# A change to a kernel

A Trainium2 kernel in raw Bass. Each change is traced through the code before it is run; then its result is given, and at the end why.

## The inputs

From the reference program:

~~~python
D_MODEL = 1024
BATCH = 1
SEQ = 1024
DEPTH = 1
DEC_BATCH = 1
DEC_SEQ = 64
PAST_LEN = 256
CHUNK = 64
MIX_WIDTH = D_MODEL
RWKV_WIDTH = MIX_WIDTH // 2
RWKV_HEAD = 64
RWKV_HEADS = RWKV_WIDTH // RWKV_HEAD
DECAY_LORA = 32
AAA_LORA = 32
GATE_LORA = 64
GLA_WIDTH = MIX_WIDTH - RWKV_WIDTH
GLA_HEADS = 4
GLA_DV = GLA_WIDTH // GLA_HEADS
GLA_DK = GLA_DV // 2
GLA_KEY_WIDTH = GLA_HEADS * GLA_DK
GLA_GATE_RANK = 16
GLA_TAU = 16.0
RWKV_PROJ = 3 * RWKV_WIDTH + DECAY_LORA + AAA_LORA + GATE_LORA
GLA_PROJ = 2 * GLA_KEY_WIDTH + GLA_WIDTH + GLA_GATE_RANK + GLA_WIDTH
IN_PROJ = RWKV_PROJ + GLA_PROJ
N_GROUPS = 4
EXPERTS_PER_GROUP = 4
N_EXPERTS = N_GROUPS * EXPERTS_PER_GROUP
TOP_K = 2
D_EXPERT = 512
RMS_EPS = 1e-6
LNX_EPS = 64e-5
kernel_name = "rwkv7_gla_hier_moe_streaming_step"
~~~

The reference program's inputs, by name, type and shape:

~~~text
x_prompt: float32 [1, 1024, 1024]
x_sample: float32 [1, 64, 1024]
c_prompt: float32 [1, 1024]
c_sample: float32 [1, 1024]
state_rwkv_shift: float32 [1, 1, 1664]
state_rwkv_wkv: float32 [1, 1, 8, 64, 64]
state_gla_kv: float32 [1, 1, 4, 64, 128]
w_ada: float32 [1, 1024, 6144]
b_ada: float32 [1, 6144]
norm1_g: float32 [1, 1024]
norm2_g: float32 [1, 1024]
w_in: float32 [1, 1024, 3216]
mu_shift: float32 [1, 1664]
w0: float32 [1, 512]
w_decay_up: float32 [1, 32, 512]
a0: float32 [1, 512]
w_a_up: float32 [1, 32, 512]
w_g_up: float32 [1, 64, 512]
k_k: float32 [1, 512]
k_a: float32 [1, 512]
r_k: float32 [1, 8, 64]
lnx_w: float32 [1, 512]
lnx_b: float32 [1, 512]
w_gla_gate_up: float32 [1, 16, 256]
b_gla_gate: float32 [1, 256]
gla_norm_g: float32 [1, 512]
w_out: float32 [1, 1024, 1024]
w_router_group: float32 [1, 1024, 4]
b_router_group: float32 [1, 4]
w_router_expert: float32 [1, 1024, 16]
b_router_expert: float32 [1, 16]
w_expert_gate: float32 [1, 16, 1024, 512]
w_expert_up: float32 [1, 16, 1024, 512]
w_expert_down: float32 [1, 16, 512, 1024]
w_ada_final: float32 [1024, 2048]
b_ada_final: float32 [2048]
normf_g: float32 [1024]
~~~

## The kernel

This version passes the check below. Parts that the changes do not touch are left out, as marked.

~~~python
from contextlib import ExitStack
import concourse.bass as bass
from concourse import mybir
F32 = mybir.dt.float32
I32 = mybir.dt.int32
U32 = mybir.dt.uint32
ALU = mybir.AluOpType
ACT = mybir.ActivationFunctionType
AX_X = mybir.AxisListType.X
P = 128
D = 1024
KT = D // P
SEQ = 1024
DEC = 64
T = SEQ + DEC
NP = SEQ // P
NT = NP + 1
# ... lines 18 to 32 left out
for _name, _n in (("mu", 13), ("w0", 4), ("a0", 4), ("kk", 4), ("ka", 4), ("rk", 4), ("lw", 4), ("lb", 4),
# ... lines 34 to 53 left out
        banks = ctx.enter_context(nc.psum_tensor("banks", [P, 8 * 512], F32))
        psum = [banks[:, 512 * i:512 * i + 512] for i in range(8)]
        c = {
            "ident": sb("ident", [P, P]), "ones": sb("ones", [P, P]), "headones": sb("headones", [P, P]),
            "after": sb("after", [P, P]),
# ... lines 59 to 93 left out
def modulation_block(nc, a, d, c, psum):
    with nc.cleanup_on_exit(), ExitStack() as ctx:
# ... lines 96 to 159 left out
        def _(sp):
# ... lines 161 to 170 left out
            for name, src in (("mu", a["mu_shift"]), ("w0", a["w0"]), ("a0", a["a0"]), ("kk", a["k_k"]),
# ... lines 172 to 194 left out
        def _(pool):
# ... lines 196 to 205 left out
            nc.gpsimd.affine_select(out=c["ident"][:, :], in_=c["ones"][:, :], pattern=[[1, P]], compare_op=ALU.is_equal,
                                    fill=0.0, base=0, channel_multiplier=-1).then_inc(ident_made, 1)
            nc.gpsimd.affine_select(out=c["after"][:, :], in_=c["ones"][:, :], pattern=[[1, P]], compare_op=ALU.is_gt,
                                    fill=0.0, base=0, channel_multiplier=-1).then_inc(ident_made, 1)
            nc.gpsimd.affine_select(out=c["upto"][:, :], in_=c["ones"][:, :], pattern=[[1, P]], compare_op=ALU.is_ge,
                                    fill=0.0, base=0, channel_multiplier=-1).then_inc(ident_made, 1)
# ... lines 212 to 297 left out
        def _(dve):
# ... lines 299 to 313 left out
            for half in range(2):
                q = slice(64 * half, 64 * half + 64)
# ... lines 316 to 320 left out
            for half in range(2):
                q = slice(64 * half, 64 * half + 64)
# ... lines 323 to 345 left out
def projection_block(nc, a, d, c, banks):
    with nc.cleanup_on_exit(), ExitStack() as ctx:
# ... lines 348 to 378 left out
        def of_bank(first, i, rows=P):
            three = banks[0:rows, 512 * first:512 * first + 1536].rearrange("p (c t) -> p c t", c=3)
# ... lines 381 to 459 left out
        def out_of(first, i, rows=P):
            lo, hi = CHUNKS[i]
            return banks[0:rows, 512 * (first + i):512 * (first + i) + hi - lo]
# ... lines 463 to 532 left out
        def _(act):
# ... lines 534 to 543 left out
            def take(n, src, done, index):
                need(act, sg(n + "_mixed"), done * 2)
                unpack(n, src, sg(n + "_read"))
                nc.scalar.copy(raw[n][:, SEQ + 1:SEQ + 2], sh[:, index]).then_inc(sg(n + "_before"), 1)
# ... lines 548 to 554 left out
            def features(j):
# ... lines 556 to 570 left out
                take("k", B, j, bass.ds(4 + j, 1))
# ... lines 572 to 585 left out
                take("r", A, j, bass.ds(j, 1))
# ... lines 587 to 591 left out
                take("v", A, j, bass.ds(8 + j, 1))
# ... lines 593 to 637 left out
        def _(dve):
# ... lines 639 to 645 left out
            def token_mix(n, dst, mu, done, index, step):
# ... lines 647 to 652 left out
                nc.vector.scalar_tensor_tensor(dst[:, X1], df[:, X1], mu, r[:, 1:SEQ + 1], ALU.mult, ALU.add).then_inc(sg(done), 1)
                nc.vector.scalar_tensor_tensor(dst[:, X2], df[:, X2], mu, r[:, SEQ + 2:], ALU.mult, ALU.add).then_inc(sg(done), 1)
# ... lines 655 to 669 left out
            token_mix("v", kk, par[:, PC["mu"] + 12:PC["mu"] + 13], "lora_mixed", slice(12, 13), 0)
            dve.wait_ge(sg("lora_made"), 3)
            def features(j):
# ... lines 673 to 685 left out
                token_mix("k", mix["k"], col("mu", j + 4), "k_mixed", bass.ds(4 + j, 1), 3 * j + 1)
# ... lines 687 to 692 left out
                token_mix("r", mix["r"], col("mu", j), "r_mixed", bass.ds(j, 1), 3 * j + 2)
# ... lines 694 to 721 left out
                token_mix("v", mix["v"], col("mu", j + 8), "v_mixed", bass.ds(8 + j, 1), 3 * j + 3)
# ... lines 723 to 770 left out
def recurrence_block(nc, a, o, d, c, psum):
    with nc.cleanup_on_exit(), ExitStack() as ctx:
# ... lines 773 to 781 left out
        MT, RBT, RKT = [sb(n, [P, 2, 512]) for n in ("MT", "RBT", "RKT")]
# ... lines 783 to 787 left out
        ATT, tB, tK, tV, tGV, Gn, SA = [sb(n, [P, 512]) for n in ("ATT", "tB", "tK", "tV", "tGV", "Gn", "SA")]
        tKI = sb("tKI", [P, 256])
        S, Ss = sb("S", [P, NJ, 64]), sb("Ss", [P, NJ, P])
# ... lines 791 to 807 left out
        def w(eng, name, value):
            need(eng, sg(name), value)
# ... lines 810 to 835 left out
        def _(sp):
            def store(n, m):
                w(sp, "x1_made", 2 * (n + 1))
# ... lines 839 to 841 left out
            def load_feats(n, u, m):
                before = reg(sp, n - 1)
                for name in ("O_done", "Y_done", "yg_made", "yr_made"):
# ... lines 845 to 848 left out
            def load_x(n, m):
                w(sp, "x1_made", 2 * n)
# ... lines 851 to 859 left out
                sp.dma_start(rbias[:, 0:NG], a["b_router_group"].to_broadcast([P, NG])).then_inc(sg("router_loaded"), 16)
                sp.dma_start(rbias[:, NG:], a["b_router_expert"].to_broadcast([P, NE])).then_inc(sg("router_loaded"), 16)
                sp.dma_start(state_in[0:64, :].rearrange("v (h k) -> v h k", h=8), a["state_rwkv_wkv"].rearrange("l b h v k -> v (l b h) k")).then_inc(sg("state_loaded"), 16)
                gla_in = a["state_gla_kv"].rearrange("l b (p q) k v -> q k (l b p) v", q=2)
                for q in range(2):
                    sp.dma_start(gin[64 * q:64 * q + 64, :, :], gla_in[q]).then_inc(sg("state_loaded"), 16)
            load_feats(0, 0, P)
            load_x(0, P)
            constants()
            load_feats(1, 1, P)
            with sp.Fori(1, 4) as k:
                for u in range(2):
                    load_feats(2 * k + u, u, P)
                    load_x(2 * k + u - 1, P)
                    store(2 * k + u - 2, P)
            load_feats(8, 0, DEC)
            load_x(7, P)
            store(6, P)
            load_x(8, DEC)
            store(7, P)
            store(8, DEC)
            for i, (wkv_out, gla_out) in enumerate(((o[3], o[4]), (o[6], o[7]))):
                sp.wait_ge(sg("wkv_turned"), i + 1)
                sp.dma_start(wkv_out.rearrange("l b h v k -> v (l b h) k"), wkv[0:64, i, :].rearrange("v (h k) -> v h k", h=8)).then_inc(sg("states_out"), 16)
                sp.wait_ge(sg("G_kept"), i + 1)
                g_out = gla_out.rearrange("l b (p q) k v -> q k (l b p) v", q=2)
                for q in range(2):
                    sp.dma_start(g_out[q], gkeep[64 * q:64 * q + 64, i, :, :]).then_inc(sg("states_out"), 16)
            sp.wait_ge(sg("states_out"), 96)
            sp.wait_ge(sg("x1_stored"), 145)
            sp.wait_ge(sg("h2_stored"), 145)
        @block.tensor
        def _(pe):
            def turn(bank, src, m, n1, name):
                for j in range(src.shape[1]):
                    mm = pe.transpose(bank[0:m, j * P:(j + 1) * P], src[:, j, 0:m], ident[:, :])
                mm.then_inc(sg(name), 1)
            def scores(banks_, lhs, rhs, m, name):
                for i in range(4):
                    for g in range(2):
                        j, q = head(2 * i + g)
                        mm = pe.matmul(banks_[g][0:m, i * P:i * P + m], lhs[q, j, 0:m], rhs[q, j, 0:m], start=True, stop=True)
                        if i == 3:
                            mm.then_inc(sg(f"{name}{g}_done"), 1)
            FIRST, SECOND = slice(0, 64), slice(64, P)
            def ready(*waits):
                waits = [(sg(name), reg(pe, value)) for name, value in waits]
                pe.wait_ge(sg("eps_made"), 2)
                for s_, value in waits:
                    need(pe, s_, value)
            def by_halves(bank, lhs, rhs, m, done):
                for i in range(4):
                    for q in halves(m):
                        mm = pe.matmul(bank[q, 64 * i:64 * i + 64], lhs[q, i, :], rhs[q, i, :], start=True, stop=True)
                mm.then_inc(done, 1)
            def back(n0, nm, m):
                def mu():
                    w(pe, "Y_read", n0)
# ... lines 918 to 936 stand in the diff
                        for q in range(4 * part, 4 * part + 4):
                            mm = pe.matmul(psum[6 + half][0:m, :], yT[:, q, 0:m], w_out[:, q, 512 * half:512 * half + 512],
                                           start=q == 0, stop=q == KT - 1)
                        if part == 1:
                            mm.then_inc(sg(f"wo{half}_done"), 1)
# ... lines 942 to 950 stand in the diff
                        for q in range(4):
                            mm = pe.transpose(b_[:, q * P:q * P + m], h2[0:m, (4 * half + q) * P:(4 * half + q + 1) * P], ident[0:m, 0:m])
                        mm.then_inc(sg(f"ht{half}_done"), 1)
                    return run
                def rt():
                    w(pe, "ht0_read", n0)
                    w(pe, "ht1_read", n0)
                    pe.wait_ge(sg("router_loaded"), 64)
                    for q in range(KT):
                        mm = pe.matmul(psum[7][0:m, 0:NG + NE], h2T[:, q, 0:m], wr[:, q, :], start=q == 0, stop=q == KT - 1)
                    mm.then_inc(sg("rt_done"), 1)
                return {"mu": mu, "gvar": gvar, "var": var, "wo0a": wo(0, 0), "wo0b": wo(0, 1), "wo1a": wo(1, 0), "wo1b": wo(1, 1), "ht0": ht(0), "ht1": ht(1), "rt": rt}
            def first_level(n, u, m, n1):
                F = feats[u]
                def start():
                    w(pe, f"feats{u}_loaded", 24 * (n + 2 - u))
                    w(pe, "TI1_made", 6 * n)
                    w(pe, "TTx1_made", 3 * n)
                    scores(psum[4:6], F[:, F_B:F_B + NJ, :], F[:, F_A:F_A + NJ, :], m, "LT")
                def swap():
                    for g in range(2):
                        w(pe, f"M0{g}_made", n1)
                        pe.matmul(psum[4 + g][0:m, 0:128], c["swap"][0:m, 0:m], M0[0:m, g, :, 1::2], start=True, stop=True).then_inc(sg(f"M0{g}_turned"), 1)
                return start, swap
            def product(n, k, g, m):
                ready((f"TI{g}_made", 6 * n + k), (f"LTm{g}_made", 5 * n + k), (f"XX{g}_made", 6 * n + k - 1))
                by_halves(psum[g], LTm[:, k % 3, g, :, :], TI[:, g, :, :], m, sg(f"X{g}_done"))
            def front(n, u, m, n0, n1, n2, m_next):
                F = feats[u]
                fA, fB, fK, fR, fV = [F[:, f:f + NJ, :] for f in (F_A, F_B, F_K, F_R, F_V)]
                fQD, fKI, fGV = F[:, F_QD:F_QD + 2, :], F[:, F_KI:F_KI + 2, :], F[:, F_GV:F_GV + 4, :]
                back.n1 = n1
                back.xx = 6 * n + (6 if m == P else 5)
                bk = back(n0, None, P) if not (isinstance(n, int) and n == 0) else {}
                start, swap = first_level(n + 1, 1 - u, m_next, n2) if m_next else (None, None)
                def filler(name):
                    if name in bk:
                        bk[name]()
                    elif name == "TB":
                        w(pe, "SA_read", n0)
                        turn(psum[6], fB, m, n1, "TB_done")
                    elif name == "TV":
                        w(pe, "TB_read", n1)
                        turn(psum[6], fV, m, n1, "TV_done")
                    elif name == "TK":
# ... lines 996 to 1031 stand in the diff
                            filler(name)
                for k in range(1, 6):
                    if k > 1:
                        for g in range(2):
                            product(n, k, g, m)
                    fillers(k, 0)
                    for g in range(2):
                        if k == 1:
                            ready(*((("S_made", n0), ("O_read", n0)) if g == 0 else ()))
                        ready((f"XX{g}_made", 6 * n + k), (f"TT{g}_made", 6 * n + k))
                        if k < 5 or m == P:
                            by_halves(psum[2 + 2 * g], TT[:, g, :, :], XX[:, k, g, :, :], m if k < 5 else 64, sg(f"Y{g}_done"))
                        by_halves(psum[3 + 2 * g], XX[:, k, g, :, :], TT[:, g, :, :], m, sg(f"YT{g}_done"))
                    fillers(k, 1)
                if m == P:
                    for g in range(2):
                        ready((f"TI{g}_made", 6 * n + 6), (f"XX{g}_made", 6 * n + 5))
                        for i in range(4):
                            mm = pe.matmul(psum[g][SECOND, 64 * i:64 * i + 64], LTo[:, g, i, :], TI[FIRST, g, i, :], start=True, stop=True)
                        mm.then_inc(sg(f"X{g}_done"), 1)
                    for g in range(2):
                        ready((f"XX{g}_made", 6 * n + 6), (f"TT{g}_made", 6 * n + 6))
                        for i in range(4):
                            mm = pe.matmul(psum[3 + 2 * g][FIRST, 64 * i:64 * i + 64], XX[SECOND, 0, g, i, :], TT[SECOND, g, i, :], start=True, stop=True)
                        mm.then_inc(sg(f"YT{g}_done"), 1)
                w(pe, "TGV_read", n1)
                w(pe, "TKI_read", n1)
                w(pe, "TI0_made", 6 * n + (6 if m == P else 5))
                for hh in range(4):
                    j, q = head(hh)
                    mm = pe.matmul(psum[2][q, j * P:(j + 1) * P], tKI[0:m, hh * 64:hh * 64 + 64], tGV[0:m, hh * P:(hh + 1) * P], start=True, stop=True)
                mm.then_inc(sg("U_done"), 1)
                w(pe, "Ss_made", 2 * n + 2)
# ... lines 1065 to 1070 stand in the diff
                    if h % 2 == 0:
                        pe.matmul(psum[6][0:m, P * j:P * j + P], fA[:, j, 0:m], Ss[:, j, :], start=True, stop=False)
                    mm = pe.matmul(psum[6][0:m, 64 * h:64 * h + 64], MT[0:m, g, i * P:i * P + m], tV[0:m, 64 * h:64 * h + 64], start=False, stop=g == 1)
                mm.then_inc(sg("G_done"), 1)
                if m_next:
                    start()
                for name in ("ht0", "ht1"):
                    if name in bk:
                        bk[name]()
                def gla_rows(heads):
                    for hh in heads:
                        j, q = head(hh)
                        pe.matmul(psum[3][:, hh * P:hh * P + m], Gs[:, hh, :], fQD[:, j, 0:m], start=True, stop=False)
                        mm = pe.matmul(psum[3][:, hh * P:hh * P + m], tGV[0:m, hh * P:(hh + 1) * P], ATT[0:m, hh * P:hh * P + m], start=False, stop=True)
                    return mm
                w(pe, "ATT0_read", n1)
                w(pe, "ATT1_read", n1)
                w(pe, "Gs_made", 2 * n + 2)
                w(pe, "TTx0_made", 3 * n + (3 if m == P else 1))
                gla_rows((0, 1))
                w(pe, "G_read", n1)
                w(pe, "TTx1_made", 3 * n + (3 if m == P else 1))
                for h in range(8):
                    g, i = h % 2, h // 2
                    mm = pe.matmul(psum[6][0:m, 64 * h:64 * h + 64], TTx[0:m, g, i, 0:m], Gn[0:m, 64 * h:64 * h + 64], start=True, stop=True)
                mm.then_inc(sg("SA_done"), 1)
                if "rt" in bk:
                    bk["rt"]()
                if m_next:
                    swap()
                gla_rows((2, 3)).then_inc(sg("O_done"), 1)
                w(pe, "TB_read", n1)
                w(pe, "TK_read", n1)
                w(pe, "SA_read", n1)
                w(pe, "G_added", 2 * n + 2)
                for h in range(8):
                    j, q = head(h)
                    pe.matmul(psum[2][q, 64 * j:64 * j + 64], tB[0:m, 64 * h:64 * h + 64], SA[0:m, 64 * h:64 * h + 64], start=True, stop=False)
                    mm = pe.matmul(psum[2][q, 64 * j:64 * j + 64], tK[0:m, 64 * h:64 * h + 64], tV[0:m, 64 * h:64 * h + 64], start=False, stop=True)
                mm.then_inc(sg("SU_done"), 1)
                if m_next:
                    w(pe, "ht1_read", n0)
                    for g in range(2):
                        product(n + 1, 1, g, m_next)
                for g in range(2):
                    w(pe, f"RBT{g}_read", n1)
                w(pe, "RKT0_read", n1)
                w(pe, "RKT1_read", n1)
                w(pe, "ATT1_read", n1)
                w(pe, "rt_read", n0)
                for h in range(8):
                    j, q = head(h)
                    g, i = h % 2, h // 2
                    y = psum[7][q, P * j:P * j + m]
                    if h % 2 == 0:
                        pe.matmul(psum[7][:, P * j:P * j + m], Ss[:, j, :], fR[:, j, 0:m], start=True, stop=False)
                    pe.matmul(y, SA[0:m, 64 * h:64 * h + 64], RBT[0:m, g, i * P:i * P + m], start=False, stop=False)
                    mm = pe.matmul(y, tV[0:m, 64 * h:64 * h + 64], RKT[0:m, g, i * P:i * P + m], start=False, stop=True)
                mm.then_inc(sg("Y_done"), 1)
# ... lines 1130 to 1143 left out
            pe.wait_ge(sg("Y_read"), 8)
# ... lines 1145 to 1151 left out
            back.n1 = 9
            bk = back(9, None, DEC)
            for name in ("mu", "gvar", "var", "wo0a", "wo0b", "wo1a", "wo1b", "ht0", "ht1", "rt"):
# ... lines 1155 to 1174 left out
        def _(act):
# ... lines 1176 to 1183 left out
            def back(n0, m):
                def yc():
                    w(act, "mu_read", n0)
                    nc.scalar.activation(flat(yrs), flat(Ys), ACT.Square).then_inc(sg("yc_squared"), 1)
                def gvar():
                    w(act, "gvar_done", n0)
                    rsqrt(flat(ors), psum[7][:, :], 1.0 / P, 1, P, "gvar_read", "gr_made", n0)
                def var():
                    w(act, "var_done", n0)
                    rsqrt(flat(yrs), psum[7][:, :], 1.0 / 64, 0, P, "var_read", "yrs_made", n0)
                def norm():
                    w(act, "x1_made", 2 * n0 if isinstance(n0, int) else back.n2)
                    nc.scalar.activation(h2T[0:m, :, :].rearrange("p a b -> p (a b)"), x1[0:m, :], ACT.Square, accum_out=st[0:m, 0:1]).then_inc(sg("x1_squared"), 1)
                    w(act, "x1_squared", n0)
                    rsqrt(st[0:m, 1:2], st[0:m, 0:1], 1.0 / D, 1, m, "x1_log", "x1_rstd", n0)
                def ht(half):
                    w(act, f"ht{half}_done", n0)
                    nc.scalar.copy(h2T[:, 4 * half:4 * half + 4, 0:m], psum[(7, 1)[half]][:, :].rearrange("p (a b) -> p a b", a=4)[:, :, 0:m]).then_inc(sg(f"ht{half}_read"), 1)
                return yc, gvar, var, norm, ht
            def lt(n, m, n0, n1):
                for g in range(2):
                    w(act, f"LT{g}_done", n1)
                    w(act, f"LTm{g}_made", 5 * n)
                    w(act, f"M0{g}_made", n0)
                    w(act, f"X{g}_done", 6 * n)
                    bank = psum[4 + g][:, :].rearrange("p (a b) -> p a b", a=4)
                    for q in halves(m):
                        nc.scalar.copy(LT[q, g, :, :], bank[q, :, q]).then_inc(sg(f"LT{g}_read"), 1)
                    if m == P:
                        nc.scalar.copy(LTo[:, g, :, :], bank[0:64, :, 64:P]).then_inc(sg(f"LT{g}_read"), 1)
            def xk(n, k, m):
                for g in range(2):
                    w(act, f"X{g}_done", 6 * n + k)
                    w(act, f"YT{g}_done", 6 * n + k - 1)
                    nc.scalar.copy(low(XX[0:m, k, g, :, :], k), low(pairs(psum[g], m), k)).then_inc(sg(f"XX{g}_made"), 1)
            def front(n, u, m, n0, n1, n2, m_next):
                first = isinstance(n, int) and n == 0
                back.n2 = reg(act, 2 * n)
                yc, gvar, var, norm, ht = back(n0, P)
                def take(bank, dst, name, free=None, scale=1.0):
                    if free:
                        w(act, free, n0)
                    w(act, name + "_done", n1)
                    nc.scalar.activation(dst, bank, ACT.Copy, scale=scale).then_inc(sg(name + "_read"), 1)
                def xt():
                    for g in range(2):
                        w(act, f"TT{g}_made", 6 * n + 6)
                        w(act, "SA_done", n0)
                        for q in halves(m):
                            nc.scalar.copy(TTx[q, g, :, q], TT[q, g, :, :]).then_inc(sg(f"TTx{g}_made"), 1)
                def x6():
                    for g in range(2):
                        w(act, f"X{g}_done", 6 * n + 6)
                        w(act, f"YT{g}_done", 6 * n + 5)
                        nc.scalar.copy(XX[64:P, 0, g, :, :], psum[g][64:P, 0:256].rearrange("p (i c) -> p i c", i=4)).then_inc(sg(f"XX{g}_made"), 1)
                def yt6():
                    for g in range(2):
                        w(act, f"YT{g}_done", 6 * n + 6)
                        nc.scalar.activation(TTx[0:64, g, :, 64:P], psum[3 + 2 * g][0:64, 0:256].rearrange("p (i c) -> p i c", i=4), ACT.Copy, scale=-1.0).then_inc(sg(f"TTx{g}_made"), 1)
                take(psum[6][0:m, :], tB[0:m, :], "TB", "SU_done")
# ... lines 1244 to 1261 stand in the diff
                take(psum[6][0:m, :], Gn[0:m, :], "G", None, -1.0)
                if m_next:
                    lt(n + 1, m_next, n1, n2)
                first or ht(0)
                first or ht(1)
                take(psum[6][0:m, :], SA[0:m, :], "SA", "Y_done")
                w(act, "SU_done", n0)
                w(act, "yg_made", n0)
                take(psum[3][:, :].rearrange("p (a b) -> p a b", a=4)[:, :, 0:m], Os[:, :, 0:m], "O")
                if m_next:
                    xk(n + 1, 1, m_next)
                w(act, "O_read", n1)
                nc.scalar.activation(ors[:, :, 0:m], Os[:, :, 0:m], ACT.Square).then_inc(sg("O_squared"), 1)
                w(act, "yr_made", n0)
                take(psum[7][:, :].rearrange("p (a b) -> p a b", a=4)[:, :, 0:m], Ys[:, :, 0:m], "Y")
            def turned(i):
                act.wait_ge(sg("S_turned"), i + 1)
                nc.scalar.copy(wkv[:, i, :], psum[6][0:64, :]).then_inc(sg("wkv_turned"), 1)
            lt(0, P, 0, 1)
            xk(0, 1, P)
            steps(act, front)
            turned(0)
            front(8, 0, DEC, 8, 9, 10, 0)
            turned(1)
            yc, gvar, var, norm, ht = back(9, DEC)
            for stage in (yc, gvar, var, norm):
                stage()
            ht(0)
            ht(1)
        @block.vector
        def _(dve):
            V = nc.vector
            dve.sem_inc(sg("x1_stored"), 1)
            dve.sem_inc(sg("h2_stored"), 1)
            dve.wait_ge(sg("zero_states"), 6)
            def constants():
                dve.wait_ge(sg("rows_loaded"), 112)
                for r in range(2):
                    nc.vector.scalar_tensor_tensor(rows[:, r, SCALE, :], rows[:, r, SCALE, :], 1.0, h2[:, :], ALU.add, ALU.mult).then_inc(sg("rows_made"), 1)
                dve.wait_ge(sg("rows_made"), 2)
                dve.wait_ge(sg("router_loaded"), 64)
            def masked(name, bank, dst, g, mk, m, n0, n1, free):
                w(dve, name + "_done", n1)
                if free:
                    w(dve, free, n0)
                nc.vector.tensor_tensor(four(dst, g, m), four_b(bank, m), mask(mk, m), ALU.mult).then_inc(sg(name + "_read"), 1)
            def back(n, u, m, r, n0):
                F = feats[1 - u]
                def mu():
                    w(dve, "mu_done", n0)
                    nc.vector.scalar_tensor_tensor(Ys[:, :, :], psum[7][:, :].rearrange("p (a b) -> p a b", a=4), -1.0 / 64, Ys[:, :, :], ALU.mult, ALU.add).then_inc(sg("mu_read"), 1)
                def yg():
                    w(dve, "gr_made", n0)
                    nc.vector.tensor_tensor(Os[:, :, :], Os[:, :, :], ors[:, :, :], ALU.mult).then_inc(sg("yg_normed"), 1)
                    w(dve, "yg_normed", n0)
                    nc.vector.tensor_tensor(yT[:, 4:8, :], Os[:, :, :], F[:, F_SG:F_SG + 4, :], ALU.mult).then_inc(sg("yg_made"), 1)
                def yr():
                    w(dve, "yrs_made", n0)
                    nc.vector.tensor_tensor(Ys[:, :, :], Ys[:, :, :], yrs[:, :, :], ALU.mult).then_inc(sg("yr_normed"), 1)
                    w(dve, "yr_normed", n0)
                    nc.vector.tensor_tensor(Ys[:, :, :], Ys[:, :, :], F[:, F_WG:F_WG + 4, :], ALU.mult).then_inc(sg("yr_gated"), 1)
                    w(dve, "yr_gated", n0)
                    nc.vector.tensor_tensor(yT[:, 0:4, :], Ys[:, :, :], F[:, F_BG:F_BG + 4, :], ALU.add).then_inc(sg("yr_made"), 1)
                def add(half):
                    cols = slice(512 * half, 512 * half + 512)
                    w(dve, f"wo{half}_done", n0)
                    w(dve, "x1_stored", 16 * (n - 1) + 1)
                    nc.vector.tensor_tensor(x1[0:m, cols], psum[6 + half][0:m, :], rows[0:m, r, GATE, cols], ALU.mult).then_inc(sg(f"gated{half}"), 1)
                    w(dve, f"gated{half}", n0)
                    w(dve, "x_loaded", 16 * n)
                    nc.vector.tensor_tensor(x1[0:m, cols], x1[0:m, cols], x[0:m, cols], ALU.add).then_inc(sg("x1_made"), 1)
                def norm():
                    w(dve, "x1_rstd", n0)
                    w(dve, "h2_stored", 16 * (n - 1) + 1)
                    nc.vector.scalar_tensor_tensor(h2[0:m, :], x1[0:m, :], st[0:m, 1:2], rows[0:m, r, SCALE, :], ALU.mult, ALU.mult).then_inc(sg("h2_scaled"), 1)
                    w(dve, "h2_scaled", n0)
                    nc.vector.tensor_tensor(h2[0:m, :], h2[0:m, :], rows[0:m, r, SHIFT, :], ALU.add).then_inc(sg("h2_made"), 1)
                def rt():
                    w(dve, "rt_done", n0)
                    nc.vector.tensor_tensor(c["logits"][0:m, bass.ds(n - 1, 1), :].rearrange("p a b -> p (a b)"), psum[7][0:m, 0:NG + NE], rbias[0:m, :], ALU.add).then_inc(sg("rt_read"), 1)
                return mu, yg, yr, add, norm, rt
            def start(n, m, n0, n1):
                for g in range(2):
                    w(dve, f"LT{g}_read", 3 * n + (3 if m == P else 1))
                    w(dve, f"M0{g}_turned", n0)
                    V.tensor_tensor(M0[0:m, g, :, :], LT[0:m, g, :, :], over4(c["level"][0:m, 0, :]), ALU.mult).then_inc(sg(f"M0{g}_made"), 1)
                for g in range(2):
                    w(dve, f"M0{g}_made", n1)
                    w(dve, f"YT{g}_done", 6 * n)
                    w(dve, f"TTx{g}_made", 3 * n)
                    V.tensor_tensor(TT[0:m, g, :, :], M0[0:m, g, :, :], over4(c["ident64"][0:m, :]), ALU.add).then_inc(sg(f"TT{g}_made"), 1)
                    w(dve, f"X{g}_done", 6 * n)
                    V.tensor_copy(TI[0:m, g, :, 1::2], over4(c["ident64"][0:m, 1::2])).then_inc(sg(f"TI{g}_odd"), 1)
            def start_turned(n, m, n1):
                for g in range(2):
                    w(dve, f"M0{g}_turned", n1)
                    w(dve, f"TI{g}_odd", n1)
                    V.tensor_tensor(TI[0:m, g, :, 0::2], psum[4 + g][0:m, 0:128].rearrange("p (i c) -> p i c", i=4),
                                    over4(c["ident64"][0:m, 0::2]), ALU.add).then_inc(sg(f"TI{g}_made"), 1)
            def front(n, u, m, n0, n1, n2, m_next):
                first = isinstance(n, int) and n == 0
                mu, yg, yr, add, norm, rt = back(n, u, P, 0, n0)
                at = bass.ds(n, 1)
                def scaled_states():
                    w(dve, "Y_done", n0)
                    w(dve, "S_made", n0)
                    for v in range(2):
                        q = slice(64 * v, 64 * v + 64)
                        nc.vector.tensor_tensor(Ss[q, :, q], S[q, :, :], c["decay_mid"][q, :, at].to_broadcast([64, NJ, 64]), ALU.mult).then_inc(sg("Ss_made"), 1)
                    w(dve, "O_done", n0)
                    w(dve, "G_made", n0)
                    for v in range(2):
                        q = slice(64 * v, 64 * v + 64)
                        nc.vector.tensor_tensor(Gs[q, v::2, :], G[q, :, :], c["gla_mid"][q, :, at].to_broadcast([64, 2, P]), ALU.mult).then_inc(sg("Gs_made"), 1)
                def update(k):
                    for g in range(2):
                        if k < 5 or m == P:
                            h_ = m if k < 5 else 64
                            w(dve, f"Y{g}_done", 5 * n + k)
                            w(dve, f"TI{g}_made", 6 * n + k)
                            to = low(TI[0:h_, g, :, :], k)
                            V.tensor_tensor(to, to, low(pairs(psum[2 + 2 * g], h_), k), ALU.subtract).then_inc(sg(f"TI{g}_made"), 1)
                        w(dve, f"YT{g}_done", 6 * n + k)
                        w(dve, f"TT{g}_made", 6 * n + k)
                        to = high(TT[0:m, g, :, :], k)
                        V.tensor_tensor(to, to, high(pairs(psum[3 + 2 * g], m), k), ALU.subtract).then_inc(sg(f"TT{g}_made"), 1)
                update(1)
                first or mu()
# ... lines 1390 to 1413 stand in the diff
                    q = slice(64 * v, 64 * v + 64)
                    nc.vector.tensor_tensor(G[q, :, :], Gs[q, v::2, :], psum[2][q, 0:256].rearrange("p (a b) -> p a b", a=2), ALU.add).then_inc(sg("G_added"), 1)
                w(dve, "G_added", 2 * n + 2)
                nc.vector.tensor_tensor(G[:, :, :], G[:, :, :], c["gla_end"][:, :, at].to_broadcast([P, 2, P]), ALU.mult).then_inc(sg("G_made"), 1)
                if m_next:
                    start(n + 1, m_next, n1, n2)
                first or rt()
                if m_next:
                    start_turned(n + 1, m_next, n2)
                w(dve, "SU_done", n1)
                for v in range(2):
                    q = slice(64 * v, 64 * v + 64)
                    nc.vector.tensor_tensor(S[q, :, :], Ss[q, :, q], psum[2][q, 0:256].rearrange("p (a b) -> p a b", a=4), ALU.add).then_inc(sg("S_added"), 1)
                w(dve, "S_added", 2 * n + 2)
                nc.vector.tensor_tensor(S[:, :, :], S[:, :, :], c["decay_end"][:, :, at].to_broadcast([P, NJ, 64]), ALU.mult).then_inc(sg("S_made"), 1)
            def keep(i):
                dve.wait_ge(sg("G_made"), 8 + i)
                nc.vector.tensor_copy(gkeep[:, i, :, :], G[:, :, :]).then_inc(sg("G_kept"), 1)
            start(0, P, 0, 1)
            start_turned(0, P, 1)
            steps(dve, front, constants)
            keep(0)
            dve.wait_ge(sg("state_loaded"), 48)
            dve.wait_ge(sg("S_turned"), 1)
            dve.wait_ge(sg("state_turned"), 1)
            dve.wait_ge(sg("G_kept"), 1)
            nc.vector.tensor_copy(S[:, :, :], psum[7][:, 0:256].rearrange("p (a b) -> p a b", a=4)).then_inc(sg("state_taken"), 1)
            nc.vector.tensor_copy(G[:, :, :], gin[:, :, :]).then_inc(sg("state_taken"), 1)
            dve.wait_ge(sg("state_taken"), 2)
            front(8, 0, DEC, 8, 9, 10, 0)
            keep(1)
            mu, yg, yr, add, norm, rt = back(9, 1, DEC, 1, 9)
            for stage in (mu, yg, yr):
                stage()
            add(0)
            add(1)
            norm()
            rt()
            dve.wait_ge(sg("G_kept"), 2)
            dve.wait_ge(sg("rt_read"), 9)
def experts_block(nc, a, d, c, psum, final_rows):
    with nc.cleanup_on_exit(), ExitStack() as ctx:
        sems = {}
        def sg(name):
            if name not in sems:
                sems[name] = nc.alloc_semaphore(name="moe_" + name)
            return sems[name]
        def sb(name, shape, dt=F32):
            return ctx.enter_context(nc.sbuf_tensor("moe_" + name, shape, dt))
        ident, ones, after, logits = c["ident"], c["ones"], c["after"], c["logits"]
        E4 = [P, NT, 4]
        E16 = [P, NT, NG, EG]
        lg, ex, eq, group = [sb(n, E4) for n in ("lg", "ex", "eq", "group")]
        le, prob, prob2 = [sb(n, E4) for n in ("le", "prob", "prob2")]
        picked = [sb(f"picked{i}", E4) for i in range(2)]
        tmp16 = sb("tmp16", E16)
        chosen = [sb(f"chosen{i}", E16) for i in range(2)]
        either = sb("either", E16)
        gmax, first, pg, emax, v1, v2 = [sb(n, [P, NT]) for n in ("gmax", "first", "pg", "emax", "v1", "v2")]
# ... lines 1473 to 1501 left out
        def w(eng, name, value):
            need(eng, sg(name), value)
# ... lines 1504 to 1559 left out
        def _(pe):
# ... lines 1561 to 1594 left out
            def step(b, u):
                first = isinstance(b, int) and b == 0
# ... lines 1597 to 1599 left out
                first or down_rows(b - 1, 1 - u, now)
# ... lines 1601 to 1638 left out
        def _(dve):
# ... lines 1640 to 1652 left out
            def one_hot_of_max(out, v, top):
                then(V.tensor_tensor(eq[:, :, :], v, wide(top, E4), ALU.is_equal))
                then(V.scalar_tensor_tensor(eq[:, :, :], c4, -4.0, eq[:, :, :], ALU.add, ALU.mult))
                then(reduce(first[:, :], eq[:, :, :], ALU.min))
                then(V.tensor_scalar(first[:, :], first[:, :], 4.0, None, ALU.add))
                then(V.tensor_tensor(out, c4, wide(first[:, :], E4), ALU.is_equal))
# ... lines 1659 to 1699 left out
            then(V.tensor_scalar(first[:, :], count[:, 0:NT], float(P), None, ALU.mult))
            then(V.tensor_tensor(over[:, :, :], total[:, :].unsqueeze(2).to_broadcast([P, NE, NT]),
                                 first[:, :].unsqueeze(1).to_broadcast([P, NE, NT]), ALU.is_gt))
# ... lines 1703 to 1770 left out
        def w(eng, name, value):
            need(eng, sg(name), value)
# ... lines 1773 to 1869 left out
~~~

## The check

Each version is built for the chip and then run in the instruction-level simulator with its race detector on. The run must end, and the outputs must be finite and agree with the reference within bounds. A version can fail by a data race, a semaphore race, a deadlock, NaN or inf, wrong values, a read of memory that it has not written, or a refusal by the build. The simulator fills memory that was never written with NaN and refuses most reads of bytes that still belong to an earlier tile. The race detector takes semaphore waits and drains, with what follows from them, as order. Queue order serves between TensorE's matmuls and transposes, except in the row-tile case below; on another engine it does not order a compute instruction's write after an earlier compute instruction's read, whatever the distance. It also counts as data races, when nothing orders them, two engines on one PSUM bank and 32-partition quadrant, reads included; two matmuls from different row tiles of one tiling mode into one bank and quadrant; and two Pool instructions in which different Q7 cores both read or both write the same 16 partitions, the cores being counted from each operand's start partition. A wait on an engine's compute instruction covers its earlier compute instructions. Most reads of SBUF or PSUM bytes last written under another tensor's name are refused, padding included.

## Change 1, to the kernel above

~~~diff
--- before.py
+++ after.py
@@ -918,19 +918,16 @@
                     pe.matmul(psum[7][:, :], headones[:, :], Ys[:, :, :].rearrange("p a b -> p (a b)"), start=True, stop=True).then_inc(sg("mu_done"), 1)
                 def gvar():
                     w(pe, "O_squared", n0)
-                    w(pe, "mu_read", n0)
+                    w(pe, "TGV_read", back.n1)
                     pe.matmul(psum[7][:, :], ones[:, :], ors[:, :, :].rearrange("p a b -> p (a b)"), start=True, stop=True).then_inc(sg("gvar_done"), 1)
                 def var():
                     w(pe, "yc_squared", n0)
                     w(pe, "gvar_read", n0)
-                    w(pe, "MT1_read", back.n1)
                     pe.matmul(psum[7][:, :], headones[:, :], yrs[:, :, :].rearrange("p a b -> p (a b)"), start=True, stop=True).then_inc(sg("var_done"), 1)
                 def wo(half, part):
                     def run():
                         if part == 0:
-                            w(pe, ("RBT0_read", "RBT1_read")[half], back.n1)
-                            if half == 1:
-                                w(pe, "var_read", n0)
+                            w(pe, ("ATT0_read", "ATT1_read")[half], back.n1)
                             w(pe, "yr_made", n0)
                             w(pe, "yg_made", n0)
                             pe.wait_ge(sg("w_out_loaded"), 16)
@@ -942,9 +939,7 @@
                     return run
                 def ht(half):
                     def run():
-                        if half == 0:
-                            w(pe, "ATT1_read", back.n1)
-                        else:
+                        if half == 1:
                             w(pe, "XX1_made", back.xx)
                         w(pe, "h2_made", n0)
                         b_ = psum[(7, 1)[half]]
@@ -996,36 +991,35 @@
                         w(pe, "TV_read", n1)
                         turn(psum[6], fK, m, n1, "TK_done")
                     elif name == "MT":
-                        w(pe, "TK_read", n1)
-                        w(pe, "Y_read", n0)
-                        w(pe, "gvar_read", n0)
+                        w(pe, "TKI_read", n1)
+                        w(pe, "TGV_read", n1)
+                        w(pe, "var_read", n0)
                         scores(psum[6:8], fK, fA, m, "MT")
                     elif name == "RBT":
                         w(pe, "MT0_read", n1)
                         w(pe, "MT1_read", n1)
-                        w(pe, "var_read", n0)
                         scores(psum[6:8], fB, fR, m, "RBT")
                     elif name == "RKT":
                         w(pe, "RBT0_read", n1)
                         w(pe, "RBT1_read", n1)
-                        w(pe, "x1_made", 2 * n)
                         scores(psum[6:8], fK, fR, m, "RKT")
                     elif name == "ATT":
                         w(pe, "RKT0_read", n1)
-                        w(pe, "TGV_read", n1)
+                        w(pe, "RKT1_read", n1)
                         for hh in range(4):
                             j, q = head(hh)
                             mm = pe.matmul(psum[6 + hh % 2][0:m, j * P:j * P + m], fKI[q, j, 0:m], fQD[q, j, 0:m], start=True, stop=True)
                             if hh >= 2:
                                 mm.then_inc(sg(f"ATT{hh % 2}_done"), 1)
                     elif name == "TGV":
-                        w(pe, "RKT1_read", n1)
+                        w(pe, "Y_read", n0)
+                        w(pe, "mu_read", n0)
                         turn(psum[7], fGV, m, n1, "TGV_done")
                     elif name == "TKI":
-                        w(pe, "ATT0_read", n1)
+                        w(pe, "TK_read", n1)
                         turn(psum[6], fKI, m, n1, "TKI_done")
-                fill = {(1, 1): ["TB", "mu"], (2, 0): ["TV"], (2, 1): ["gvar", "TK"], (3, 0): ["MT"], (3, 1): ["var"], (4, 0): ["RBT"],
-                        (4, 1): ["wo0a", "wo0b"], (5, 0): ["wo1a"], (5, 1): ["wo1b", "RKT", "TGV", "ATT", "TKI"]}
+                fill = {(1, 1): ["TB", "mu"], (2, 0): ["TV", "TGV"], (2, 1): ["gvar", "TK"], (3, 0): ["TKI", "var"], (3, 1): ["MT"], (4, 0): ["RBT"],
+                        (4, 1): ["RKT"], (5, 0): ["ATT"], (5, 1): ["wo0a", "wo0b", "wo1a", "wo1b"]}
                 def fillers(k, part):
                     for name in fill.get((k, part), ()):
                         if name in bk or name in ("TB", "TV", "TK", "MT", "RBT", "RKT", "TGV", "ATT", "TKI"):
@@ -1065,6 +1059,8 @@
                 w(pe, "MT0_read", n1)
                 w(pe, "MT1_read", n1)
                 w(pe, "TV_read", n1)
+                w(pe, "ATT0_read", n1)
+                w(pe, "gated0", n0)
                 for h in range(8):
                     j, q = head(h)
                     g, i = h % 2, h // 2
@@ -1244,18 +1240,18 @@
                 xk(n, 2, m)
                 take(psum[6][0:m, :], tV[0:m, :], "TV", "Y_done")
                 first or yc()
+                take(psum[7][0:m, :], tGV[0:m, :], "TGV", "O_done")
                 first or gvar()
                 take(psum[6][0:m, :], tK[0:m, :], "TK", "SU_done")
                 xk(n, 3, m)
+                take(psum[6][0:m, 0:256], tKI[0:m, :], "TKI", "U_done")
                 first or var()
                 xk(n, 4, m)
                 xk(n, 5, m)
-                first or norm()
-                take(psum[7][0:m, :], tGV[0:m, :], "TGV", "O_done")
-                take(psum[6][0:m, 0:256], tKI[0:m, :], "TKI", "U_done")
+                xt()
                 if m == P:
                     x6()
-                xt()
+                first or norm()
                 if m == P:
                     yt6()
                 w(act, "SA_done", n0)
@@ -1390,24 +1386,24 @@
                 update(2)
                 scaled_states()
                 first or yg()
+                update(3)
                 masked("MT0", psum[6], MT, 0, "after", m, n0, n1, "G_done")
                 masked("MT1", psum[7], MT, 1, "after", m, n0, n1, "G_done")
-                update(3)
                 masked("RBT0", psum[6], RBT, 0, "upto", m, n0, n1, "Y_done")
                 masked("RBT1", psum[7], RBT, 1, "upto", m, n0, n1, "Y_done")
-                first or yr()
                 update(4)
-                first or add(0)
-                update(5)
-                first or add(1)
                 masked("RKT0", psum[6], RKT, 0, "upto", m, n0, n1, "Y_done")
                 masked("RKT1", psum[7], RKT, 1, "upto", m, n0, n1, "Y_done")
+                first or yr()
                 for g in range(2):
                     w(dve, f"ATT{g}_done", n1)
                     w(dve, "O_done", n0)
                     V.tensor_tensor(ATT[0:m, :].rearrange("p (j g b) -> p g j b", j=2, g=2)[:, g, :, 0:m],
                                     psum[6 + g][0:m, 0:256].rearrange("p (j b) -> p j b", j=2)[:, :, 0:m],
                                     c["upto"][0:m, 0:m].unsqueeze(1).to_broadcast([m, 2, m]), ALU.mult).then_inc(sg(f"ATT{g}_read"), 1)
+                update(5)
+                first or add(0)
+                first or add(1)
                 first or norm()
                 w(dve, "U_done", n1)
                 for v in range(2):
~~~

### Trace

**Step 1. The hunks in order.**
- PE `gvar`: `mu_read` n0 becomes `TGV_read` back.n1 (bank 7).
- PE `var`: the `MT1_read` wait is dropped (bank 7).
- PE `wo`: waits become `ATT0_read`/`ATT1_read`; `RBT*_read` and `var_read` are dropped (banks 6, 7).
- PE `ht(0)`: the `ATT1_read` wait is dropped (bank 7).
- PE fillers: new waits for MT, RBT, RKT, ATT, TGV, TKI, and a new `fill` table (banks 6, 7).
- PE G rows: gain `ATT0_read` n1 and `gated0` n0 (bank 6).
- ACT: `TGV`, `TKI` takes and `xt` move up; `norm` moves after `x6`.
- DVE: `update(3)` goes before the MT masks, `yr` goes after the RKT masks, `update(5)` and both `add` calls go after ATT.

**Step 2. PE order in a middle trip (n = 3, n0 = 3, n1 = 4).**
Y/YT1, TB, mu, X2, TV, TGV, Y/YT2, gvar, TK, X3, TKI, var, Y/YT3, MT, X4, RBT, Y/YT4, RKT, X5, ATT, Y/YT5, wo0a to wo1b, X6, YT6, U, G.

**Step 3. Does bank 7 pass cleanly through this trip?**
mu writes it and DVE reads it (`mu_read` reaches 3). TGV waits `w(pe, "mu_read", n0)`, so it comes after that read. gvar waits `TGV_read` 4, which ACT's take increments. var waits `gvar_read` 3. MT1 waits `var_read` 3. RBT waits `MT1_read`, RKT waits `RBT1_read`, and ATT waits `RKT1_read`. wo1 waits `ATT1_read` 4. ht0 waits `h2_made` 3; DVE increments it after `add(1)`, whose `gated1` it has itself waited for. Inside the loop the chain holds, and the mu read is protected by TGV's wait alone.

**Step 4. Bank 6 in the same trip.**
TB, TV and TK are linked by their reads. TKI waits `TK_read`, MT0 waits `TKI_read`, then come RBT, RKT and ATT0. wo0 waits `ATT0_read` 4. The G rows wait `gated0` 3; that semaphore gets one increment in each front from n = 1, so front 3 supplies the third. At n = 0 the wait is for 0, and `ATT0_read` 1 covers the bank instead. Both closed.

**Step 5. Can the three engines block each other in front 3?**
ACT runs TV, yc (`mu_read`), TGV, gvar, TK, xk3, TKI, var, xk4, xk5, xt, x6, norm, yt6. PE issues TGV before gvar and TK before X3, matching that order. TKI precedes Y3, and Y3 needs only xk3, which ACT runs before the TKI take. var's matmul comes before MT and before xk4.

DVE runs update(2), states, yg, update(3), MT, RBT, update(4), RKT, yr, ATT, update(5), adds, norm. update(3) needs Y3/YT3, which PE issues before MT. X4 needs `TI*_made` from update(3). RKT is issued before X5, which needs update(4). ATT is issued before Y5, and update(5) comes after ATT.

xt needs `TT*_made` 24 from update(5), which needs Y5/YT5; Y5 needs XX from xk5, ahead of xt. PE's wo needs `yr_made`, whose source var is already done. X6 then needs update(5), and x6 precedes ACT's norm, which needs `x1_made` from the adds. DVE's norm needs `x1_rstd`, and U does not depend on that norm. No cycle shows.

**Step 6. Do the moved writes hit live SBUF data?**
The take of tGV waits `O_done` n0 and the take of tKI waits `U_done` n0, so the preceding trip's readers have finished. xt waits `SA_done` n0 before overwriting `TTx`. Its three increments per g (two from xt, one from yt6) still total 3n + 3, the number that SA and `gla_rows` await. `ATT` waits `O_done`. DVE's later `yr` writes Ys, while ACT's take of Y waits `yr_made` n0. These stand.

**Step 7. Trip 0 and the last front.**
At n = 0, `bk` is empty, so mu, gvar, var and wo are skipped; the waits `mu_read` 0 and `var_read` 0 pass at once. At n = 8 with m = 64, the fillers run in the same order, with `TGV_read` reaching 9 and the ATT reads reaching 9.

**Step 8. The back half outside a front.**
After front 8, PE sets `back.n1 = 9` and `bk = back(9, None, DEC)`, then lists "mu", "gvar", "var", "wo0a" and so on. There is no TGV between mu and gvar here. Does gvar still come after DVE's read of the mu result?

mu waits `Y_read` 9 and writes `psum[7][:, :]`, incrementing `mu_done` to 9. gvar then waits:
- `O_squared` 9: ACT increments it in front 8 before taking Y, so it is already 9 when `Y_read` reaches 9.
- `TGV_read` 9: one increment per front, nine after fronts 0 to 8, also reached during front 8.

Both waits are met before the tail's mu matmul even starts. gvar's matmul into `psum[7][:, :]` can follow mu's immediately. DVE's `mu()` waits `mu_done` 9 and reads `psum[7][:, :]` into Ys, incrementing `mu_read` to 9. Nothing on PE's path to gvar now waits for that ninth `mu_read`; the removed line did.

**Step 9. Could another wait order this pair?**
`yc_squared` 9 follows `mu_read` 9, but it is awaited by var, after gvar. ACT's wait on `mu_read` does not hold PE. The body of the tail's name loop (line 1155 on) is left out; the printed definitions contain the only visible waits. A wait before the loop could not cover the read, since DVE reads only after the loop's mu matmul. The Trainium skill's "PSUM — Partial Sum Buffer" says a TensorE write and a VectorE read on one bank and quadrant at once raise a collision, so a semaphore guard is needed. This pair overlaps in all four quadrants and in the same bytes.

**Step 10. Remaining tail places.**
var waits `gvar_read` 9 and `yc_squared` 9. wo1 lost `var_read`, but `yr_made` 9 follows `yrs_made` 9, which follows the read of var's result. ht0 is covered by `h2_made` 9. These add no fault.

**Step 11. Weighing.**
The fronts look ordered and free of cycles. The tail's gvar write against DVE's mu read on bank 7 is unordered on every schedule. Values might also come out wrong, but the detector should meet the race first. The forecast is a data race on PSUM bank 7 in the final `back(9)`.

Verdict before the run: it fails with a data race (chance of passing: 4 in 100).

### Result

The version failed with a data race.

~~~text
PsumBankConflict: PSUM bank conflict (core 0): DVE READ(banks) and the earlier PE WRITE(banks) both use PSUM bank 7, partitions 0-31, and nothing orders them: the earlier instruction is PE instruction #4549 and engine DVE is only synchronized with PE instructions through #4548.
Prior Instruction I-5082 :  PE Matmult wait:S[TGV_read]>=9 out=[dt.float32@banks_set+3584:[[4096, 128], [1, 512]]] in=[dt.float32@mixer_ors_set:[[512, 128], [1, 512]], dt.float32@ones_set:[[128, 128], [1, 128]]] start_tensor_calc=True stop_tensor_calc=True tile_size=(128, 128) tile_position=(0, 0)  update:S[gvar_done]++1
Current Instruction I-6811 : DVE TensorScalarPtr wait:S[mu_done]>=9 out=[dt.float32@mixer_Ys_set:[[512, 128], [1, 512]]] in=[dt.float32@banks_set+3584:[[4096, 128], [1, 512]], -0.015625, dt.float32@mixer_Ys_set:[[512, 128], [1, 512]]] op0=AluOpType.mult reverse0=False op1=AluOpType.add reverse1=False apply_transpose=False is_tensor_scalar_addr=False is_scalar_tensor_tensor=True is_tensor_tensor_scan=False negate_second_output=False  update:S[mu_read]++1
~~~

## Trying a fix

Step 8 found this: the prior instruction is the tail's `gvar` matmul with `TGV_read` >= 9, the current one DVE's `mu()` read with `mu_done` >= 9, both on bank 7. The repair must order PE's `gvar` after the ninth `mu_read`, beside the new wait.

~~~diff
--- before.py
+++ after.py
@@ -920,4 +920,5 @@
                     w(pe, "O_squared", n0)
                     w(pe, "TGV_read", back.n1)
+                    w(pe, "mu_read", n0)
                     pe.matmul(psum[7][:, :], ones[:, :], ors[:, :, :].rearrange("p a b -> p (a b)"), start=True, stop=True).then_inc(sg("gvar_done"), 1)
                 def var():
~~~

With `mu_read` n0 awaited, the tail's second write to bank 7 follows DVE's read. Inside the fronts TGV has already waited for the same count, so no new cycle arises. DVE's tail `mu()` needs only `mu_done` 9, which precedes the wait. The tail's `wo1` and `ht0` stay covered by `yr_made` and `h2_made`. The remaining risk is a hidden fault in the reordered fronts or in left-out lines, which looks small. Chance of passing: 90 in 100.

The patched version passed the check.

The failing and the passing run together show that `gvar` must follow DVE's `mu_read`; the patched version was not run on a chip. The patch cures the fault and keeps `TGV_read`. In the fronts the filler "TGV" already awaits the same count, so the line adds order only in the tail. It gives up only the unsafe overlap there. A `mu_read` wait in the tail loop, between "mu" and "gvar", would be another place; no run tested it.

## Why change 1 failed

The check, and the page "PSUM — Partial Sum Buffer" of the Trainium skill, decide the case: two engines on one bank and quadrant must be ordered. Before the change, `w(pe, "mu_read", n0)` stood in `gvar` itself, so it protected every caller, the tail included.

A chip would be harmed: that page says such an overlap raises `PSUM_COLLISION` and can return wrong data, and `gvar` may also overwrite mu's result.

The trace in hindsight. The forecast before the first run was right, and step 8 decided it.

Step 5 is false where it says "Y3 needs only xk3". `ready` also asks for `TT*_made` at 6n+3, which is 21 at n = 3, supplied by DVE's update(2). That adds no cycle. Step 1 is inexact where it lists new waits for RBT and RKT: there the diff only drops a wait, `var_read` from RBT and `x1_made` from RKT.

Step 9 had to leave the loop body unread; the failing run settles that doubt, since it shows no order there. The patched version's passing run also reports no fault for the fronts, which steps 3 to 7 had closed, nor for the tail's var, wo1 and ht0, closed in step 10. No second fault showed.

To carry over. When a wait is replaced by one on a later stage that implies it in the loop, check every other caller of the same helper, such as a tail that skips that stage, and count whether the new semaphore is already at its value there.
